# A change to a kernel

A Trainium2 kernel in Tile for eight cores. Each change is traced through the code before it is run; then its result is given, and at the end why.

## The inputs

From the reference program:

~~~python
D_MODEL = 2048
BATCH = 1
SEQ = 512
DEPTH = 1
CTX_LEN = 256
GRID_W = 64
HEAD_DIM = 128
DA_HEADS = 8
DA_HALF = HEAD_DIM // 2
MLA_HEADS = 8
MLA_NOPE = 128
MLA_ROPE = 64
MLA_V = 128
Q_RANK = 384
KV_RANK = 256
ROPE_DIM = 64
ROPE_BASE = 10000.0
D_FF = 5632
CONV_W = 3
N_MOD = 6
EPS = 1e-6
Q_BLOCK = 128
DA_WIDTH = DA_HEADS * HEAD_DIM
MLA_WIDTH = MLA_HEADS * MLA_V
MIX_WIDTH = DA_WIDTH + MLA_WIDTH
MLA_QK = MLA_NOPE + MLA_ROPE
IN_WIDTH = 3 * DA_WIDTH + Q_RANK + KV_RANK + MLA_ROPE
DA_SCALE = 1.0 / math.sqrt(DA_HALF)
MLA_SCALE = 1.0 / math.sqrt(MLA_QK)
kernel_name = "hybrid_diffattn_mla_convffn_dit_layer"
_drawn_inputs = setup_float32
def setup_float32(seed: int = 0) -> dict:
    key = jax.random.key(0)
    ks = jax.random.split(key, 24)
    f32 = jnp.float32
    def nrm(k, shape, fan_in, gain=1.0):
        return (gain * fan_in ** -0.5) * jax.random.normal(k, shape, f32)
    def gain(k, shape):
        return 1.0 + 0.05 * jax.random.normal(k, shape, f32)
    L = DEPTH
    return {
        "x": jax.random.normal(ks[0], (BATCH, SEQ, D_MODEL), f32),
        "c": jax.random.normal(ks[1], (BATCH, D_MODEL), f32),
        "ctx": jax.random.normal(ks[2], (BATCH, CTX_LEN, D_MODEL), f32),
        "c_ctx": jax.random.normal(ks[3], (D_MODEL,), f32),
        "w_ada": nrm(ks[4], (L, D_MODEL, N_MOD * D_MODEL), D_MODEL, 0.5),
        "b_ada": 0.02 * jax.random.normal(ks[5], (L, N_MOD * D_MODEL), f32),
        "norm1_w": gain(ks[6], (L, D_MODEL)),
        "w_in": nrm(ks[7], (L, D_MODEL, IN_WIDTH), D_MODEL),
        "q_norm_w": gain(ks[8], (L, Q_RANK)),
        "kv_norm_w": gain(ks[9], (L, KV_RANK)),
        "w_uq": nrm(ks[10], (L, Q_RANK, MLA_HEADS * MLA_QK), Q_RANK),
        "w_ukv": nrm(ks[11], (L, KV_RANK, MLA_HEADS * (MLA_NOPE + MLA_V)), KV_RANK),
        "lambda_q1": 0.1 * jax.random.normal(ks[12], (L, DA_HALF), f32),
        "lambda_k1": 0.1 * jax.random.normal(ks[13], (L, DA_HALF), f32),
        "lambda_q2": 0.1 * jax.random.normal(ks[14], (L, DA_HALF), f32),
        "lambda_k2": 0.1 * jax.random.normal(ks[15], (L, DA_HALF), f32),
        "subln_w": gain(ks[16], (L, HEAD_DIM)),
        "w_o": nrm(ks[17], (L, MIX_WIDTH, D_MODEL), MIX_WIDTH),
        "norm2_w": gain(ks[18], (L, D_MODEL)),
        "w_up": nrm(ks[19], (L, D_MODEL, 2 * D_FF), D_MODEL),
        "conv_w": nrm(ks[20], (L, CONV_W, D_FF), CONV_W),
        "conv_b": 0.02 * jax.random.normal(ks[21], (L, D_FF), f32),
        "w_down": nrm(ks[22], (L, D_FF, D_MODEL), D_FF),
        "final_w": gain(ks[23], (D_MODEL,)),
    }
def setup_float32(seed=0):
    import zlib
    import numpy as np
    out = dict(_drawn_inputs(seed))
    spreads = {}
    factors = {'norm1_w': 8.0,
     'q_norm_w': 8.0,
     'kv_norm_w': 8.0,
     'w_uq': 3.329,
     'lambda_q1': 7.862,
     'lambda_k1': 3.184,
     'lambda_q2': 64.0,
     'lambda_k2': 7.039,
     'subln_w': 6.104,
     'norm2_w': 3.615,
     'conv_b': 8.0}
    for name, (base, spread) in spreads.items():
        noise = np.random.default_rng([zlib.crc32(name.encode()), seed]).standard_normal(out[name].shape)
        drawn = base * np.exp(spread * noise) if base else spread * noise
        out[name] = __import__('jax').numpy.asarray(drawn.astype(out[name].dtype))
    for name, factor in factors.items():
        out[name] = (out[name] * factor).astype(out[name].dtype)
    return out
def setup_inputs():
    return {k: jnp.asarray(v).astype(jnp.bfloat16) for k, v in setup_float32(0).items()}
~~~

## The kernel

This version passes the check below. Parts that the changes do not touch are left out, as marked.

~~~python
import math
import numpy as np
import concourse.bass as bass
from concourse import mybir
from concourse.masks import make_identity
AF = mybir.ActivationFunctionType
ALU = mybir.AluOpType
AX = mybir.AxisListType
ET = mybir.EngineType
BF = mybir.dt.bfloat16
F32 = mybir.dt.float32
F16 = mybir.dt.float16
GROUPS = [list(range(8))]
W8 = ("core_a", "core_b", "hbm")
D = 2048
KC = 16
EPS = 1e-6
FF = 704
LAMBDA_INIT = 0.8 - 0.6 * math.exp(0.0)
DA_SCALE = 1.0 / 8.0
# ... lines 21 to 45 left out
def kernel(tc, ins, outs):
# ... lines 47 to 49 left out
    cst_d = nc.inline_tensor(np.ascontiguousarray(_rope_tables()).astype(np.float16), name="k_const_tables")
# ... lines 51 to 58 left out
    ):
        def psA(shape, dt=F32, name="pA"):
            return ps.tile(shape, dt, name=name, tag="A", bufs=4)
        def psS(shape, dt=F32, name="pS"):
            return ps.tile(shape, dt, name=name, tag="S", bufs=2)
# ... lines 64 to 67 left out
        def send(cc, i, dst, src, pat, mode="repeat", **kw):
            red = mode == "reduce"
            inc = cc.remote_dma_broadcast_einops(dst, src, remote_sem=cc.sems[i], **{mode: pat}, **kw)
            cc.wait_inc(cc.sems[i], inc, acquire=[dst], acquire_for_writing=[src] if red else [])
# ... lines 72 to 75 left out
        def big(dst, src, depth=3):
            i = nc.sync.dma_start(dst, src)
            if len(loads) >= depth:
                tc.add_manual_dep(
                    i.ins,
                    loads[-depth].ins.name,
                    mybir.DependencyInfo(mybir.DependencyClass.Sync, mybir.DependencyReason.DATA),
                    reason="load pacing",
                )
            loads.append(i)
            return i
# ... lines 87 to 97 left out
        wc = sb.tile([128, KC, FF], BF, name="wc", tag="T2")
        def load_c(k0, k1, eng=None):
            src = ins["w_in"][0, k0 * 128 : k1 * 128, 3072:3776].rearrange("(k p) n -> p k n", p=128)
            if eng is None:
                big(wc[:, k0:k1, :], src)
            else:
                eng.dma_start(wc[:, k0:k1, :], src)
        rowsA = sb.tile([32, 128], BF, name="rowsA")
        load_c(0, 2, nc.scalar)
        pid = nc.sync.partition_id()
        nc.scalar.dma_start(rowsA[0:16, :], ins["c"][0, :].rearrange("(k f) -> k f", f=128))
        nc.scalar.dma_start(rowsA[16:32, :], ins["c_ctx"].rearrange("(k f) -> k f", f=128))
        ident = sb.tile([128, 128], BF, name="ident")
        make_identity(nc, ident[:])
        ident16 = sb.tile([128, 128], F16, name="ident16")
        nc.vector.tensor_copy(ident16[:], ident[:])
# ... lines 114 to 121 left out
        for v in range(2):
            t = sb.tile([128, KC, 256], BF, name=f"wada1_{v}", tag="ada", bufs=4)
            for h in range(2):
                big(
                    t[:, h * 8 : h * 8 + 8, :],
                    ins["w_ada"][0, h * 1024 : h * 1024 + 1024, bass.ds(pid * 256 + v * D, 256)].rearrange(
                        "(k p) n -> p k n", p=128
                    ),
                )
                if v == 0 and h == 0:
                    nc.sync.dma_start(xo[0:64, :], ins["x"][0, bass.ds(pid * 64, 64), :])
                    nc.scalar.dma_start(xo[64:96, :], ins["ctx"][0, :, :])
# ... lines 134 to 151 stand in the diff
        adaG = sb.tile([128, 8, 8], F32, name="adaG")
# ... lines 153 to 159 stand in the diff
        junk = wk.tile([128, D], BF, name="junk", tag="part", bufs=3)
        ssx = sb.tile([128, 2], F32, name="ssx")
        CA = 1152
        nc.scalar.activation(junk[0:96, 0:CA], xo[:, 0:CA], AF.Square, accum_out=ssx[0:96, 0:1])
        nc.vector.scalar_tensor_tensor(
            junk[0:96, CA:D], xo[:, CA:D], 1.0, xo[:, CA:D], op0=ALU.mult, op1=ALU.mult, accum_out=ssx[0:96, 1:2]
        )
        nc.vector.tensor_tensor(ssx[0:96, 0:1], ssx[0:96, 0:1], ssx[0:96, 1:2], op=ALU.add)
        rx = rstd_of(ssx[0:96, 0:1], float(D), 96)
        xn = wk.tile([96, D], F16, name="xn", tag="part", bufs=3)
        xnT = []
        for h in range(2):
            nc.vector.tensor_scalar(
                xn[:, h * 1024 : h * 1024 + 1024], xo[:, h * 1024 : h * 1024 + 1024], rx[0:96], None, op0=ALU.mult
            )
        siluA = sb.tile([32, 128], F16, name="siluA")
        nc.vector.scalar_tensor_tensor(siluA[:], thA[:], 1.0, rowsA[:], op0=ALU.add, op1=ALU.mult)
        for h in range(2):
            tp = psA([128, 8, 128], F16, name="xtp")
            for k in range(8):
                kk = h * 8 + k
                nc.tensor.transpose(tp[:, k, 0:96], xn[:, kk * 128 : kk * 128 + 128], ident16[0:96, 0:96])
            t = sb.tile([128, 8, 96], F16, name=f"xnT{h}")
            if h == 0:
                nc.vector.tensor_copy(t[:], tp[:, :, 0:96])
# ... lines 185 to 191 stand in the diff
        nc.vector.tensor_scalar(cT[:].rearrange("p q k -> p (q k)"), cps[:], 0.5, None, op0=ALU.mult)
        aps = psA([128, 4, 2], name="aps")
        for v in range(2):
            for j in range(2):
                o = aps[:, v * 2 + j, :]
                for k in range(KC):
                    nc.tensor.matmul(
                        o, lhsT=wada1[v][:, k, j * 128 : j * 128 + 128], rhs=cT[:, :, k], start=(k == 0), stop=False
                    )
                nc.tensor.matmul(
                    o, lhsT=bada[0:1, v, j * 128 : j * 128 + 128], rhs=ones[0:1, 0:2], start=False, stop=True
                )
# ... lines 204 to 238 stand in the diff
        adaV = adaG[:].rearrange("p r (v j q) -> p v q r j", v=2, j=2, q=2)
        aM = sb.tile([128, 2, KC], F32, name="aM")
        for q in range(2):
            nc.vector.scalar_tensor_tensor(
# ... lines 243 to 299 stand in the diff
            t1 = wk.tile([128, 512], F32, name="rp1", tag="part", bufs=3)
            t2 = wk.tile([128, 512], F32, name="rp2", tag="part", bufs=3)
# ... lines 302 to 326 stand in the diff
            s = psS([128, 768], name="scD")
            sl = slice(i * 64, i * 64 + 64)
            for lo, hi in ((0, 512), (512, 768)):
                nc.tensor.matmul(s[:, lo:hi], lhsT=qT[sl, q0 : q0 + 128], rhs=kT[sl, lo:hi], start=True, stop=True)
            st_["D", t, i] = soft(s, "ab"[i])
        def soft(s, name):
            nm = wk.tile([128, 1], F32, name="nm" + name)
            nc.vector.tensor_reduce(nm[:], s[:], op=ALU.max, axis=AX.X, negate=True)
            P = wk.tile([128, 768], BF, name="P" + name, tag="P", bufs=4)
            sm = wk.tile([128, 1], F32, name="sm" + name)
            nc.scalar.activation(P[:], s[:], AF.Exp, bias=nm[:], scale=1.0, accum_out=sm[:])
            return P, sm
        def keys_major(P):
            tp = psA([128, 6, 128], BF, name="ptp")
            for i in range(6):
                nc.tensor.transpose(tp[:, i, :], P[:, i * 128 : i * 128 + 128], ident[:])
# ... lines 343 to 347 left out
        def combine_da(t):
            (P1, s1), (P2, s2) = st_["D", t, 0], st_["D", t, 1]
            cf = wk.tile([128, 1], F32, name="cf")
            nc.vector.reciprocal(cf[:], s2[:])
            nc.vector.scalar_tensor_tensor(cf[:], cf[:], neglam[:], s1[:], op0=ALU.mult, op1=ALU.mult)
            Wc = wk.tile([128, 768], BF, name="Wc", tag="Wn")
            nc.vector.scalar_tensor_tensor(Wc[:], P2[:], cf[:], P1[:], op0=ALU.mult, op1=ALU.add)
            e1 = wk.tile([128, 1], F32, name="e1")
            nc.vector.tensor_scalar(e1[:], s1[:], s1[:], EPS, op0=ALU.mult, op1=ALU.mult)
            st_["C", t] = Wc, e1
        def flip_da(t):
            st_["F", t] = keys_major(st_["C", t][0])
        def flop_da(t):
            st_["W", t] = keys_out(st_["F", t], "d")
        def values_da(t):
            WT, e1 = st_["W", t], st_["C", t][1]
            po = psA([128, 128], name="po")
            for i in range(6):
                nc.tensor.matmul(po[:], lhsT=WT[:, i, :], rhs=V[:, i, :], start=i == 0, stop=i == 5)
            jk = wk.tile([128, 128], BF, name="jk", bufs=1)
            so = wk.tile([128, 1], F32, name="so")
            nc.scalar.activation(jk[:], po[:], AF.Square, accum_out=so[:])
            st_["po", t] = po, rstd_of(so[:], 128.0, 128, bias=e1[:])
        def norm_da(t):
            po, ro = st_["po", t]
            ob = wk.tile([128, 128], BF, name="ob")
            nc.vector.tensor_scalar(ob[:], po[:], ro[:], None, op0=ALU.mult)
            st_["O", t] = ob
        def mix_da(t):
            pt = psA([128, 128], BF, name="ot")
            nc.tensor.transpose(pt[:], st_["O", t][:], ident[:])
            mT = wk.tile([128, 128], BF, name="mTd", bufs=4)
            nc.scalar.activation(mT[:], pt[:], AF.Copy, scale=subs[:])
            st_["md", t] = mT
        def score_mla(t):
            q0 = t * 128
            qn, qr, kn, kr, _ = st_["mla"]
            s = psS([128, 768], name="scM")
            for lo, hi in ((0, 512), (512, 768)):
                nc.tensor.matmul(s[:, lo:hi], lhsT=qn[:, q0 : q0 + 128], rhs=kn[:, lo:hi], start=True, stop=False)
                nc.tensor.matmul(s[:, lo:hi], lhsT=qr[:, q0 : q0 + 128], rhs=kr[:, lo:hi], start=False, stop=True)
            st_["M", t] = soft(s, "m")
        def prob_mla(t):
            P, s = st_["M", t]
            r = wk.tile([128, 1], F32, name="rm")
            nc.vector.reciprocal(r[:], s[:])
            Pm = wk.tile([128, 768], BF, name="Pm", tag="Wn")
            nc.vector.tensor_scalar(Pm[:], P[:], r[:], None, op0=ALU.mult)
            st_["Pm", t] = Pm
        def flip_mla(t):
            st_["Fm", t] = keys_major(st_["Pm", t])
        def flop_mla(t):
            st_["Wm", t] = keys_out(st_["Fm", t], "m")
        def values_mla(t):
            WT, Vm = st_["Wm", t], st_["mla"][4]
# ... lines 403 to 409 stand in the diff
            md, mm = st_["md", t], st_["mm", t]
            wop = wk.tile([128, D], BF, name="part", tag="part", bufs=3)
            for n in range(4):
                p = psA([128, 512], name="wops")
                sl = slice(n * 512, n * 512 + 512)
                nc.tensor.matmul(p[:], lhsT=md[:], rhs=wo[:, 0, sl], start=True, stop=False)
                nc.tensor.matmul(p[:], lhsT=mm[:], rhs=wo[:, 1, sl], start=False, stop=True)
                nc.scalar.copy(wop[:, sl], p[:])
            rs = wk.tile([128, 256], BF, name="rs")
            reduce_scatter(rs[:], wop[:], "rs")
            st_["rs", t] = rs
        def c_stats():
            ssc = sb.tile([128, 2], F32, name="ssc")
            nc.scalar.activation(junk2[0:96, 0:384], cps0[:], AF.Square, accum_out=ssc[0:96, 0:1])
            nc.scalar.activation(junk2[0:96, 384:640], cps1[:, 0:256], AF.Square, accum_out=ssc[0:96, 1:2])
            ms = wk.tile([128, 2], F32, name="msc", bufs=1)
            nc.scalar.activation(ms[0:96, 0:1], ssc[0:96, 0:1], AF.Identity, bias=epsb[0:96, 1:2], scale=192.0 / 384.0)
            nc.scalar.activation(ms[0:96, 1:2], ssc[0:96, 1:2], AF.Identity, bias=epsb[0:96, 0:1], scale=1.0 / 256.0)
            rc = wk.tile([128, 2], F32, name="rc", bufs=1)
            nc.gpsimd.tensor_tensor(rc[0:96], ms[0:96], mhalf[0:96].to_broadcast([96, 2]), op=ALU.pow)
            st_["rc"] = rc
        def c_norm():
            rc = st_["rc"]
            cN = sb.tile([96, 704], F16, name="cN", tag="T6")
            nc.vector.scalar_tensor_tensor(
                cN[:, 0:384], cps0[:], rc[0:96, 0:1], lnb[:, 0:384], op0=ALU.mult, op1=ALU.mult
            )
            nc.vector.scalar_tensor_tensor(
                cN[:, 384:640], cps1[:, 0:256], rc[0:96, 1:2], lnb[:, 384:640], op0=ALU.mult, op1=ALU.mult
            )
            nc.scalar.copy(cN[:, 640:704], cps1[:, 256:320])
            ctp = psA([128, 512], F16, name="ctp")
            for i in range(3):
                nc.tensor.transpose(
                    ctp[:, i * 64 : i * 64 + 64], cN[0:64, i * 128 : i * 128 + 128], ident16[0:64, 0:64]
                )
            for i in range(2):
                nc.tensor.transpose(
                    ctp[:, 192 + i * 96 : 288 + i * 96], cN[:, 384 + i * 128 : 512 + i * 128], ident16[0:96, 0:96]
                )
            nc.tensor.transpose(ctp[0:64, 384:480], cN[:, 640:704], ident16[0:96, 0:96])
# ... lines 451 to 461 stand in the diff
        def mla_proj():
            GC = st_["GC"]
            p = psA([128, 512], name="qrps")
            for k in range(3):
                nc.tensor.matmul(
                    p[0:64, :], lhsT=wuq[:, k, 128:192], rhs=GC[:, :, k * 64 : k * 64 + 64], start=k == 0, stop=k == 2
                )
            qrr = wk.tile([64, 512], F16, name="qrr", tag="rt", bufs=3)
            nc.scalar.copy(qrr[:], p[0:64, :])
            kr = sb.tile([64, 768], F16, name="kr")
            krr = wk.tile([64, 512], F16, name="krr", tag="rt", bufs=3)
            nc.vector.tensor_copy(krr[:].rearrange("p (r t) -> p r t", r=8), GC[0:64, :, 384:448])
            nc.gpsimd.tensor_copy(kr[:, 512:768].rearrange("p (r t) -> p r t", r=8), GC[0:64, :, 448:480])
            kn = sb.tile([128, 768], F16, name="kn")
            for lo, n, o in ((0, 64, 0), (64, 32, 512)):
                p = psA([128, 512], name="knps")
                for k in range(2):
                    b = 192 + k * 96 + lo
                    nc.tensor.matmul(
                        p[:, 0 : 8 * n], lhsT=wukv[:, k, 0:128], rhs=GC[:, :, b : b + n], start=k == 0, stop=k == 1
                    )
                nc.scalar.copy(kn[:, o : o + 8 * n], p[:, 0 : 8 * n])
            qr = sb.tile([64, 512], F16, name="qr")
            rope(kr[:, 0:512], krr[:], 64)
            rope(qr[:], qrr[:], 64)
            qn = sb.tile([128, 512], F16, name="qn")
            p = psA([128, 512], name="qnps")
            for k in range(3):
                nc.tensor.matmul(p[:], lhsT=wuq[:, k, 0:128], rhs=GC[:, :, k * 64 : k * 64 + 64], start=k == 0, stop=k == 2)
            nc.scalar.copy(qn[:], p[:])
            cks = sb.tile([128, 2, 768], F16, name="cks", tag="T6")
            for k in range(2):
                b = 192 + k * 96
                nc.gpsimd.tensor_copy(cks[:, k, 0:512].rearrange("p (r t) -> p r t", r=8), GC[:, :, b : b + 64])
                nc.gpsimd.tensor_copy(cks[:, k, 512:768].rearrange("p (r t) -> p r t", r=8), GC[:, :, b + 64 : b + 96])
# ... lines 497 to 499 left out
        def mla_values(cks):
            Vm = st_["mla"][4]
            for i0, i1 in ((0, 4), (4, 6)):
                p = psA([128, 512], name="vmps")
                for i in range(i0, i1):
                    for k in range(2):
                        nc.tensor.matmul(
                            p[:, (i - i0) * 128 : (i - i0) * 128 + 128],
                            lhsT=cks[:, k, i * 128 : i * 128 + 128],
                            rhs=wukv[:, k, 128:256],
                            start=k == 0,
                            stop=k == 1,
                        )
                nc.scalar.copy(Vm[:, i0:i1, :].rearrange("p i v -> p (i v)"), p[:, 0 : (i1 - i0) * 128])
        def ada_rest(vs, dram):
# ... lines 515 to 538 left out
            src = dram[:, :, :].rearrange("r v f -> r (v f)").unsqueeze(0).to_broadcast([16, 8, n * 128])
            nc.sync.dma_start(vb[:, vs[0] : vs[-1] + 1, :].rearrange("p v f -> p (v f)"), src)
        def ada_fold():
            nc.vector.scalar_tensor_tensor(a2b[:], vb[:, 2, :], 1.0, nb[:, 0, :], op0=ALU.add, op1=ALU.mult)
        def ada_last():
            nc.vector.tensor_scalar(vb[:, 3, :], vb[:, 3, :], 0.5, None, op0=ALU.mult)
        X2 = sb.tile([128, 4, 256], F32, name="X2")
        def row_sums(src, name):
            j2 = wk.tile([128, 256], BF, name="j2", bufs=1)
            ss = wk.tile([128, 1], F32, name="ss" + name)
            nc.scalar.activation(j2[:], src, AF.Square, accum_out=ss[:])
            p = psA([128, 1], name="stat")
            nc.tensor.matmul(p[:], lhsT=blk, rhs=ss[:], start=True, stop=True)
            return p
        def norm2_stats(t):
            x2 = X2[:, t, :]
            nc.gpsimd.tensor_tensor(x2, st_["rs", t][:], vb[:, 0, :], op=ALU.mult)
            nc.gpsimd.tensor_tensor(x2, x2, xr[:, t, :], op=ALU.add)
# ... lines 557 to 559 left out
        def norm2_share(t):
            dst = GH[t // 2][:, t % 2]
            with opened([dst], stream="gh") as cc:
                r = st_["hr", t]
                h2 = wk.tile([128, 256], F32, name="h2", tag="x3")
                nc.vector.scalar_tensor_tensor(h2[:], X2[:, t, :], r[:], a2b[:], op0=ALU.mult, op1=ALU.mult)
                h2b = wk.tile([128, 256], BF, name="h2b")
                nc.vector.tensor_tensor(h2b[:], h2[:], vb[:, 1, :], op=ALU.add)
                pt = psA([128, 2, 128], BF, name="h2t")
                for j in range(2):
                    nc.tensor.transpose(pt[:, j, :], h2b[:, j * 128 : j * 128 + 128], ident[:])
                hs = wk.tile([128, 8, 2, 16], BF, name="hs")
                for j in range(2):
# ... lines 573 to 579 stand in the diff
            w = hi - lo
            t1 = wk.tile([128, 257], F32, name="cv")
            nc.vector.tensor_scalar(
                t1[0:n, 0:w],
                gb[0:n, m, lo : lo + w],
                tap(1, m, n),
                tap(0, m, n),
                op0=ALU.mult,
                op1=ALU.add,
            )
            for j in (1, 2):
                nc.vector.scalar_tensor_tensor(
                    t1[0:n, 0:w],
                    gb[0:n, m, lo + j : lo + j + w],
                    tap(1 + j, m, n),
                    t1[0:n, 0:w],
                    op0=ALU.mult,
                    op1=ALU.add,
                )
            th = wk.tile([128, 257], F32, name="th")
            nc.scalar.activation(th[0:n, 0:w], t1[0:n, 0:w], AF.Tanh, scale=0.5)
            st_["gate", h, m] = t1, th, lo, hi, n
        def gate_mul(h, m):
            t1, th, lo, hi, n = st_["gate", h, m]
            w = hi - lo
            sg = wk.tile([128, 257], BF, name="sg")
            nc.vector.scalar_tensor_tensor(
                sg[0:n, 0:w], th[0:n, 0:w], 1.0, t1[0:n, 0:w], op0=ALU.add, op1=ALU.mult
            )
            nc.vector.tensor_tensor(aT[0:n, m, lo:hi], sg[0:n, 0:w], ub[0:n, m, lo:hi], op=ALU.mult)
            if m == 5:
                nc.vector.tensor_copy(aT[64:128, m, lo:hi], aT[0:64, m, lo:hi])
        def up(h, m):
            c0 = h * 256
            src = GH[h][:].rearrange("p t r c -> p (t r) c")
# ... lines 615 to 635 left out
        def down(t, mid=None):
            dn = wk.tile([128, D], BF, name="part2", tag="part", bufs=3)
            ts = slice(t * 128, t * 128 + 128)
            for pair in range(2):
# ... lines 640 to 655 left out
                nc.scalar.copy(dn[:, pair * 1024 : pair * 1024 + 512], P[0][:])
# ... lines 657 to 662 left out
        def last_stats(t):
            x3 = wk.tile([128, 256], F32, name="x3", tag="x3")
            nc.vector.tensor_tensor(x3[:], st_["y", t][:], vb[:, 3, :], op=ALU.mult)
            nc.vector.tensor_tensor(x3[:], x3[:], X2[:, t, :], op=ALU.add)
            st_["f", t] = x3, row_sums(x3[:], "f")
        def last_share(t):
            x3, p = st_["f", t]
            og = wk.tile([128, 8, 256], BF, name="og", tag="part", bufs=3)
            with opened([og[:]], stream="gh") as cc:
                r = rstd_of(p[:], float(D), 128)
                ob = wk.tile([128, 256], BF, name="fin")
                nc.vector.scalar_tensor_tensor(ob[:], x3[:], r[:], nb[:, 1, :], op0=ALU.mult, op1=ALU.mult)
# ... lines 675 to 678 left out
        wo = sb.tile([128, 2, D], BF, name="wo")
        wada2 = []
        def load_ada(v):
            t = sb.tile([128, KC, 256], BF, name=f"wada2_{v}", tag="ada", bufs=4)
            for a, b in ((0, 6), (6, 11), (11, 16)):
                big(
                    t[:, a:b, :],
                    ins["w_ada"][0, a * 128 : b * 128, bass.ds(pid * 256 + (v + 2) * D, 256)].rearrange(
                        "(k p) n -> p k n", p=128
# ... lines 688 to 698 stand in the diff
                xr[:, t, :],
                ins["x"][0, bass.ds(pid * 16 + t * 128, 16), :].rearrange("t (c f) -> (t c) f", f=256),
            )
        nb = sb.tile([128, 2, 256], BF, name="nb")
        for i, src in enumerate((ins["norm2_w"][0, :], ins["final_w"])):
            v = src.rearrange("(c f) -> c f", f=256)
            nc.sync.dma_start(nb[:, i, :], v.unsqueeze(0).to_broadcast([16, 8, 256]))
        wg = sb.tile([128, KC, FF], BF, name="wg", tag="T4")
        wu = sb.tile([128, KC, 768], BF, name="wu", tag="T3")
        vb = sb.tile([128, 4, 256], BF, name="vb")
        a2b = sb.tile([128, 256], F32, name="a2b")
        def load_up(c0, c1, ks, both=(0, 1)):
            for i in both:
                W, off = ((wg, 0), (wu, 5632))[i]
                for a, b in zip(ks, ks[1:]):
                    big(
                        W[:, a:b, c0:c1],
                        ins["w_up"][0, a * 128 : b * 128, bass.ds(pid * FF + off + c0, c1 - c0)].rearrange(
                            "(k p) n -> p k n", p=128
# ... lines 718 to 803 stand in the diff
        nc.gpsimd.tensor_copy(wu[:, :, 704:768], wg[:, :, 640:704])
        load_ada(3)
        wd = sb.tile([128, 6, D], BF, name="wd", tag="T2")
        up(0, 0)
# ... lines 808 to 825 left out
        for m in range(5):
            big(wd[:, m, :], ins["w_down"][0, m * 128 : m * 128 + 128, :])
        for i in range(2):
            big(wd[i * 64 : i * 64 + 64, 5, :], ins["w_down"][0, 640:704, :])
# ... lines 830 to 848 left out
~~~

## The check

Each version is built for the chip and then run in the instruction-level simulator with its race detector on. The run must end, and the outputs must be finite and agree with the reference within bounds. A version can fail by a data race, a semaphore race, a deadlock, NaN or inf, wrong values, a read of memory that it has not written, or a refusal by the build. The simulator fills memory that was never written with NaN and refuses most reads of bytes that still belong to an earlier tile. Tile gives a tile its slot at its first write; tiles of one tag take their slots in the order in which the code first writes them, while other ready work may be reordered; a deadlock over slots is found when the kernel is built.

## Change 1, to the kernel above

~~~diff
--- before.py
+++ after.py
@@ -134,18 +134,15 @@
             wada1.append(t)
         bada = sb.tile([1, 6, 256], BF, name="bada")
         nc.sync.dma_start(bada[:], ins["b_ada"].rearrange("o (v n) -> o v n", v=6)[:, :, bass.ds(pid * 256, 256)])
-        rowsB = sb.tile([41, 128], BF, name="rowsB")
-        nc.vector.memset(rowsB[:], 0.0)
-        for r0, r1, w, src in (
-            (0, 16, 128, ins["norm1_w"][0, :].rearrange("(k f) -> k f", f=128)),
-            (16, 17, 128, ins["subln_w"][:, :]),
-            (17, 22, 128, ins["conv_b"][0, 0:640].rearrange("(k f) -> k f", f=128)),
-            (22, 37, 128, ins["conv_w"][0, :, 0:640].rearrange("j (k f) -> j k f", f=128)),
-            (37, 38, 64, ins["conv_b"][:, 640:704]),
-            (38, 41, 64, ins["conv_w"][0, :, 640:704]),
-        ):
-            nc.scalar.dma_start(rowsB[r0:r1, 0:w], src)
-        NQ = 2
+        rowsN = sb.tile([16, 128], BF, name="rowsN")
+        nc.sync.dma_start(rowsN[:], ins["norm1_w"][0, :].rearrange("(k f) -> k f", f=128))
+        lnb = wk.tile([96, 640], BF, name="lnb", tag="Wn")
+        for r in range(1, 8):
+            load_c(2 * r, 2 * r + 2)
+            if r == 3:
+                nc.sync.dma_start(lnb[:, 0:384], ins["q_norm_w"][0, :].partition_broadcast(96))
+                nc.sync.dma_start(lnb[:, 384:640], ins["kv_norm_w"][0, :].partition_broadcast(96))
+        NQ = 4
         KQ = KC // NQ
         G_t = sb.tile([128, NQ, 8, KQ, 96], F16, name="G", tag="T4")
         G = [G_t[:, i] for i in range(NQ)]
@@ -153,7 +150,7 @@
         first = opened([*G, adaG[:]], sems=NQ + 1)
         cc = first.__enter__()
         def send_rows(i):
-            src = xnT[i][:]
+            src = xnT[i // 2][:, (i % 2) * KQ : (i % 2) * KQ + KQ, :]
             send(cc, i, G[i].rearrange("p r k t -> p r (k t)"), src.rearrange("p k t -> p (k t)"), "R p f -> S p R f")
         thA = sb.tile([32, 128], F32, name="thA")
         nc.scalar.activation(thA[:], rowsA[:], AF.Tanh, scale=0.5)
@@ -185,7 +182,6 @@
             else:
                 nc.scalar.copy(t[:], tp[:, :, 0:96])
             xnT.append(t)
-        send_rows(0)
         cps = psA([128, 32], F16, name="cps")
         nc.tensor.transpose(cps[:], siluA[:], ident16[0:32, 0:32])
         cT = sb.tile([128, 2, KC], F16, name="cT")
@@ -204,35 +200,44 @@
         adaS = sb.tile([128, 8], F32, name="adaS")
         nc.vector.tensor_copy(adaS[:], aps[:].rearrange("p a q -> p (a q)"))
         send(cc, NQ, adaG[:], adaS[:], "R p f -> S p R f")
-        rps = psA([128, 41], BF, name="rps")
-        nc.tensor.transpose(rps[:], rowsB[:], ident[0:41, 0:41])
-        rT = sb.tile([128, 41], F32, name="rT")
-        nc.vector.tensor_copy(rT[:], rps[:])
+        rps = psA([128, 16], BF, name="rps")
+        nc.tensor.transpose(rps[:], rowsN[:], ident[0:16, 0:16])
+        n1T = sb.tile([128, 16], F32, name="n1T")
+        nc.vector.tensor_copy(n1T[:], rps[:])
         wqkv = sb.tile([128, KC, 3, 128], BF, name="wqkv", tag="T5")
-        for h in range(4):
+        def load_qkv(h):
             for s in range(3):
                 big(
                     wqkv[:, h * 4 : h * 4 + 4, s, :],
-                    ins["w_in"][
-                        0, h * 512 : (h + 1) * 512, bass.ds(pid * 128 + s * 1024, 128)
-                    ].rearrange("(k p) n -> p k n", p=128),
+                    ins["w_in"][0, h * 512 : (h + 1) * 512, bass.ds(pid * 128 + s * 1024, 128)].rearrange(
+                        "(k p) n -> p k n", p=128
+                    ),
                     depth=4,
                 )
-        cst = sb.tile([128, 1152], F16, name="cst")
-        big(cst[:], cst_d[:, :])
-        cosT, sinT, rotT = cst[:, 0:512], cst[:, 512:1024], cst[:, 1024:1152]
-        for h in range(1, 8):
-            load_c(h * 2, h * 2 + 2)
-        lnb = wk.tile([96, 640], BF, name="lnb", tag="Wn")
-        nc.sync.dma_start(lnb[:, 0:384], ins["q_norm_w"][0, :].partition_broadcast(96))
-        nc.sync.dma_start(lnb[:, 384:640], ins["kv_norm_w"][0, :].partition_broadcast(96))
-        lamv = sb.tile([128, 4, 64], BF, name="lamv")
-        for i, n in enumerate(("lambda_q1", "lambda_k1", "lambda_q2", "lambda_k2")):
-            nc.sync.dma_start(lamv[:, i, :], ins[n][0, :].partition_broadcast(128))
+        load_qkv(0)
+        load_qkv(1)
         wuq = sb.tile([128, 3, 192], BF, name="wuq")
         big(wuq[:], ins["w_uq"][0, :, :].rearrange("(k p) n -> p k n", p=128))
         wukv = sb.tile([128, 2, 256], BF, name="wukv")
         big(wukv[:], ins["w_ukv"][0, :, :].rearrange("(k p) n -> p k n", p=128))
+        load_qkv(2)
+        cst = sb.tile([128, 1152], F16, name="cst")
+        big(cst[:], cst_d[:, :])
+        cosT, sinT, rotT = cst[:, 0:512], cst[:, 512:1024], cst[:, 1024:1152]
+        load_qkv(3)
+        lamv = sb.tile([128, 4, 64], BF, name="lamv")
+        for i, n in enumerate(("lambda_q1", "lambda_k1", "lambda_q2", "lambda_k2")):
+            nc.sync.dma_start(lamv[:, i, :], ins[n][0, :].partition_broadcast(128))
+        rowsB = sb.tile([25, 128], BF, name="rowsB")
+        nc.vector.memset(rowsB[:], 0.0)
+        for r0, r1, w, src in (
+            (16, 17, 128, ins["subln_w"][:, :]),
+            (17, 22, 128, ins["conv_b"][0, 0:640].rearrange("(k f) -> k f", f=128)),
+            (22, 37, 128, ins["conv_w"][0, :, 0:640].rearrange("j (k f) -> j k f", f=128)),
+            (37, 38, 64, ins["conv_b"][:, 640:704]),
+            (38, 41, 64, ins["conv_w"][0, :, 640:704]),
+        ):
+            nc.sync.dma_start(rowsB[r0 - 16:r1 - 16, 0:w], src)
         blk_t = sb.tile([128, 128], F32, name="blk")
         big(blk_t[:], blk_d[:, :])
         blk = blk_t[:]
@@ -243,57 +248,75 @@
                 aM[:, q, :].rearrange("p (r j) -> p r j", j=2),
                 adaV[:, 1, q],
                 1.0,
-                rT[:, 0:16].rearrange("p (r j) -> p r j", j=2),
+                n1T[:].rearrange("p (r j) -> p r j", j=2),
                 op0=ALU.add,
                 op1=ALU.mult,
             )
         sM = sb.tile([128, 2, KC], F32, name="sM")
         nc.gpsimd.tensor_copy(sM[:].rearrange("p q (r j) -> p q r j", j=2), adaV[:, 0])
-        send_rows(1)
-        first.__exit__(None, None, None)
-        hT = sb.tile([128, KC, 768], F16, name="hT", tag="T3")
+        send_rows(0)
         hO = sb.tile([128, KC, 96], F16, name="hO", tag="T6")
-        for i in range(NQ):
+        cps0 = psA([96, 384], name="cps0")
+        cps1 = psA([96, 320], name="cps1")
+        for k in range(KC):
             for q, (lo, n) in enumerate(((0, 64), (64, 32))):
-                dst = hO[:, i * KQ : i * KQ + KQ, lo : lo + n]
-                av = aM[:, q, i * KQ : i * KQ + KQ].unsqueeze(2).to_broadcast([128, KQ, n])
-                sv = sM[:, q, i * KQ : i * KQ + KQ].unsqueeze(2).to_broadcast([128, KQ, n])
-                nc.gpsimd.tensor_tensor(dst, xnT[i][:, :, lo : lo + n], av, op=ALU.mult)
-                nc.gpsimd.tensor_tensor(dst, dst, sv, op=ALU.add)
-        qps = psA([128, 512], name="qps")
-        kps = psS([128, 768], name="kps")
-        vps = psS([128, 768], name="vps")
-        for k in range(KC):
-            for q, (lo, n, o) in enumerate(((0, 64, 0), (64, 32, 512))):
                 nc.vector.tensor_scalar(
-                    hT[:, k, o : o + 8 * n].rearrange("p (r t) -> p r t", r=8),
-                    G[k // KQ][:, :, k % KQ, lo : lo + n],
+                    hO[:, k, lo : lo + n],
+                    xnT[k // 8][:, k % 8, lo : lo + n],
                     aM[:, q, k : k + 1],
                     sM[:, q, k : k + 1],
                     op0=ALU.mult,
                     op1=ALU.add,
                 )
             st, sp = k == 0, k == KC - 1
-            nc.tensor.matmul(qps[:], lhsT=wqkv[:, k, 0, :], rhs=hT[:, k, 0:512], start=st, stop=sp)
-            nc.tensor.matmul(kps[:, 0:512], lhsT=wqkv[:, k, 1, :], rhs=hT[:, k, 0:512], start=st, stop=sp)
-            nc.tensor.matmul(kps[:, 512:768], lhsT=wqkv[:, k, 1, :], rhs=hT[:, k, 512:768], start=st, stop=sp)
-            for i in range(6):
-                nc.tensor.matmul(
-                    vps[:, i * 128 : i * 128 + 128],
-                    lhsT=hT[:, k, i * 128 : i * 128 + 128],
-                    rhs=wqkv[:, k, 2, :],
-                    start=st and i in (0, 4),
-                    stop=sp and i in (3, 5),
-                )
-        qraw = wk.tile([128, 512], F16, name="qraw", tag="rt", bufs=3)
-        nc.scalar.activation(qraw[:], qps[:], AF.Copy, scale=DA_SCALE)
-        kraw = wk.tile([128, 512], F16, name="kraw", tag="rt", bufs=3)
-        nc.vector.tensor_copy(kraw[:], kps[:, 0:512])
+            nc.tensor.matmul(cps0[:], lhsT=hO[:, k, :], rhs=wc[:, k, 0:384], start=st, stop=sp)
+            nc.tensor.matmul(cps1[:], lhsT=hO[:, k, :], rhs=wc[:, k, 384:704], start=st, stop=sp)
+        tick = sb.tile([128, 2], F32, name="tick")
+        nc.gpsimd.tensor_copy(tick[:, 0:1], hO[:, 3, 95:96])
+        send_rows(1)
+        nc.gpsimd.tensor_copy(tick[:, 1:2], hO[:, 15, 95:96])
+        send_rows(2)
+        send_rows(3)
+        first.__exit__(None, None, None)
+        hT = sb.tile([128, KC, 768], F16, name="hT", tag="T3")
+        qps = psA([128, 512], name="qps")
+        kps = psA([128, 512], name="kps")
+        vps = psS([128, 1024], name="vps")
+        def qkv(k0, k1):
+            for k in range(k0, k1):
+                for q, (lo, n, o) in enumerate(((0, 64, 0), (64, 32, 512))):
+                    nc.vector.tensor_scalar(
+                        hT[:, k, o : o + 8 * n].rearrange("p (r t) -> p r t", r=8),
+                        G[k // KQ][:, :, k % KQ, lo : lo + n],
+                        aM[:, q, k : k + 1],
+                        sM[:, q, k : k + 1],
+                        op0=ALU.mult,
+                        op1=ALU.add,
+                    )
+                st, sp = k == 0, k == KC - 1
+                nc.tensor.matmul(qps[:], lhsT=wqkv[:, k, 0, :], rhs=hT[:, k, 0:512], start=st, stop=sp)
+                nc.tensor.matmul(kps[:], lhsT=wqkv[:, k, 1, :], rhs=hT[:, k, 0:512], start=st, stop=sp)
+                for i in range(6):
+                    nc.tensor.matmul(
+                        vps[:, i * 128 : i * 128 + 128],
+                        lhsT=hT[:, k, i * 128 : i * 128 + 128],
+                        rhs=wqkv[:, k, 2, :],
+                        start=st and i in (0, 4),
+                        stop=sp and i == 3,
+                    )
+                nc.tensor.matmul(vps[:, 768:1024], lhsT=wqkv[:, k, 1, :], rhs=hT[:, k, 512:768], start=False, stop=sp)
         kT = sb.tile([128, 768], F16, name="kT")
-        nc.scalar.copy(kT[:, 512:768], kps[:, 512:768])
         V = sb.tile([128, 6, 128], BF, name="V")
-        nc.scalar.copy(V[:].rearrange("p i v -> p (i v)"), vps[:])
         qT = sb.tile([128, 512], F16, name="qT")
+        def qkv_out():
+            qraw = wk.tile([128, 512], F16, name="qraw", tag="rt", bufs=3)
+            nc.scalar.activation(qraw[:], qps[:], AF.Copy, scale=DA_SCALE)
+            kraw = wk.tile([128, 512], F16, name="kraw", tag="rt", bufs=3)
+            nc.vector.tensor_copy(kraw[:], kps[:])
+            nc.scalar.copy(kT[:, 512:768], vps[:, 768:1024])
+            rope(qT[:], qraw[:], 128)
+            rope(kT[:, 0:512], kraw[:], 128)
+            nc.scalar.copy(V[:].rearrange("p i v -> p (i v)"), vps[:, 0:768])
         def rope(dst, raw, rows):
             pr = psA([128, 512], name="ropeps")
             nc.tensor.matmul(pr[0:rows, :], lhsT=rotT[0:rows, 0:rows], rhs=raw, start=True, stop=True)
@@ -302,25 +325,23 @@
             nc.gpsimd.tensor_tensor(t1[0:rows, :], raw, cosT[0:rows, :], op=ALU.mult)
             nc.vector.tensor_tensor(t2[0:rows, :], pr[0:rows, :], sinT[0:rows, :], op=ALU.mult)
             nc.vector.tensor_tensor(dst, t1[0:rows, :], t2[0:rows, :], op=ALU.add)
-        cps0 = psA([96, 384], name="cps0")
-        cps1 = psA([96, 320], name="cps1")
-        def c_gemm(k0, k1):
-            for k in range(k0, k1):
-                st, sp = k == 0, k == KC - 1
-                nc.tensor.matmul(cps0[:], lhsT=hO[:, k, :], rhs=wc[:, k, 0:384], start=st, stop=sp)
-                nc.tensor.matmul(cps1[:], lhsT=hO[:, k, :], rhs=wc[:, k, 384:704], start=st, stop=sp)
+        rT = sb.tile([128, 25], F32, name="rT")
         lprod = sb.tile([128, 2, 64], F32, name="lprod")
         lsum = sb.tile([128, 2], F32, name="lsum")
-        for i in range(2):
-            nc.gpsimd.tensor_tensor(lprod[:, i, :], lamv[:, 2 * i, :], lamv[:, 2 * i + 1, :], op=ALU.mult)
-        nc.vector.tensor_reduce(lsum[:], lprod[:], op=ALU.add, axis=AX.X)
-        nc.scalar.activation(lsum[:], lsum[:], AF.Exp)
         neglam = sb.tile([128, 1], F32, name="neglam")
-        nc.vector.scalar_tensor_tensor(
-            neglam[:], lsum[:, 1:2], -LAMBDA_INIT, lsum[:, 0:1], op0=ALU.add, op1=ALU.subtract
-        )
         subs = sb.tile([128, 1], F32, name="subs")
-        nc.vector.tensor_scalar(subs[:], rT[:, 16:17], 1.0 - LAMBDA_INIT, None, op0=ALU.mult)
+        def lam_rows():
+            rps2 = psA([128, 25], BF, name="rps2")
+            nc.tensor.transpose(rps2[:], rowsB[:], ident[0:25, 0:25])
+            nc.vector.tensor_copy(rT[:], rps2[:])
+            for i in range(2):
+                nc.gpsimd.tensor_tensor(lprod[:, i, :], lamv[:, 2 * i, :], lamv[:, 2 * i + 1, :], op=ALU.mult)
+            nc.vector.tensor_reduce(lsum[:], lprod[:], op=ALU.add, axis=AX.X)
+            nc.scalar.activation(lsum[:], lsum[:], AF.Exp)
+            nc.vector.scalar_tensor_tensor(
+                neglam[:], lsum[:, 1:2], -LAMBDA_INIT, lsum[:, 0:1], op0=ALU.add, op1=ALU.subtract
+            )
+            nc.vector.tensor_scalar(subs[:], rT[:, 0:1], 1.0 - LAMBDA_INIT, None, op0=ALU.mult)
         st_ = {}
         def score_da(t, i):
             q0 = t * 128
@@ -403,7 +424,7 @@
             po = psA([128, 128], name="pom")
             for i in range(6):
                 nc.tensor.matmul(po[:], lhsT=Vm[:, i, :], rhs=WT[:, i, :], start=i == 0, stop=i == 5)
-            mT = wk.tile([128, 128], BF, name="mTm")
+            mT = wk.tile([128, 128], BF, name="mTm", bufs=4)
             nc.scalar.copy(mT[:], po[:])
             st_["mm", t] = mT
         def out_proj(t):
@@ -451,11 +472,11 @@
             st_["ctp"] = ctp
         def c_share():
             ctp = st_["ctp"]
-            cT2 = sb.tile([128, 480], F16, name="cT2", tag="xnT0")
+            cT2 = wk.tile([128, 480], F16, name="cT2", tag="rt", bufs=3)
             nc.vector.memset(cT2[64:128, 384:480], 0.0)
             nc.vector.tensor_copy(cT2[:, 0:384], ctp[:, 0:384])
             nc.vector.tensor_copy(cT2[0:64, 384:480], ctp[0:64, 384:480])
-            GC = sb.tile([128, 8, 480], F16, name="GC", tag="T5")
+            GC = sb.tile([128, 8, 480], F16, name="GC", tag="ada", bufs=4)
             with opened([GC[:]], stream="c") as cc:
                 send(cc, 0, GC[:], cT2[:], "R p f -> S p R f")
             st_["GC"] = GC
@@ -573,7 +594,7 @@
                     nc.vector.tensor_copy(hs[:, :, j, :], pt[:, j, :].rearrange("p (t c) -> p c t", c=8))
                 send(cc, 0, dst, hs[:].rearrange("p c j t -> p (c j t)"), "R p f -> S p R f")
         def tap(j, m, n):
-            c = 17 + j * 5 + m if m < 5 else 37 + j
+            c = 1 + j * 5 + m if m < 5 else 21 + j
             return rT[0:n, c : c + 1]
         def conv_gate(h, m, n):
             lo, hi = (0, 255) if h == 0 else (255, 512)
@@ -688,11 +709,6 @@
                     ),
                 )
             wada2.append(t)
-        load_ada(0)
-        for i in range(2):
-            big(wo[:, i, :], ins["w_o"][0, bass.ds(pid * 128 + i * 1024, 128), :])
-        load_ada(1)
-        load_ada(2)
         xr = sb.tile([128, 4, 256], BF, name="xr")
         for t in range(4):
             nc.sync.dma_start(
@@ -718,86 +734,91 @@
                         ),
                     )
         junk2 = wk.tile([128, 640], BF, name="junk2", tag="P", bufs=4)
+        c_stats()
+        c_norm()
+        c_share()
+        load_ada(0)
+        for i in range(2):
+            big(wo[:, i, :], ins["w_o"][0, bass.ds(pid * 128 + i * 1024, 128), :])
+        load_ada(1)
+        load_ada(2)
         load_up(0, 256, (0, 6, 11, 16))
         load_up(256, FF, (0, 3, 6, 9, 12, 16), (0,))
-        c_gemm(0, 5)
-        rope(qT[:], qraw[:], 128)
-        rope(kT[:, 0:512], kraw[:], 128)
-        c_gemm(5, 13)
+        qkv(0, 8)
+        cks = mla_proj()
+        qkv(8, 12)
+        lam_rows()
+        mla_values(cks)
+        score_mla(0)
+        qkv(12, 16)
+        qkv_out()
+        prob_mla(0)
+        flip_mla(0)
+        score_mla(1)
+        flop_mla(0)
         score_da(0, 0)
+        values_mla(0)
+        prob_mla(1)
+        flip_mla(1)
         score_da(0, 1)
-        c_gemm(13, KC)
-        c_stats()
+        flop_mla(1)
+        score_mla(2)
+        values_mla(1)
+        combine_da(0)
+        flip_da(0)
         score_da(1, 0)
-        combine_da(0)
-        c_norm()
+        prob_mla(2)
+        flip_mla(2)
+        flop_da(0)
+        values_da(0)
         score_da(1, 1)
-        flip_da(0)
-        c_share()
-        flop_da(0)
+        flop_mla(2)
+        norm_da(0)
+        values_mla(2)
+        mix_da(0)
         combine_da(1)
-        values_da(0)
-        score_da(2, 0)
         flip_da(1)
-        norm_da(0)
-        score_da(2, 1)
+        score_mla(3)
+        out_proj(0)
         flop_da(1)
         values_da(1)
-        mix_da(0)
-        combine_da(2)
-        cks = mla_proj()
+        score_da(2, 0)
+        prob_mla(3)
         norm_da(1)
-        flip_da(2)
-        score_mla(0)
-        flop_da(2)
+        flip_mla(3)
+        score_da(2, 1)
         mix_da(1)
-        values_da(2)
-        mla_values(cks)
-        score_mla(1)
-        prob_mla(0)
-        norm_da(2)
-        flip_mla(0)
-        score_da(3, 0)
-        flop_mla(0)
-        prob_mla(1)
-        values_mla(0)
-        flip_mla(1)
-        mix_da(2)
-        out_proj(0)
-        score_da(3, 1)
-        flop_mla(1)
-        values_mla(1)
+        flop_mla(3)
         out_proj(1)
+        values_mla(3)
         GH = [sb.tile([128, 2, 8, 256], BF, name=f"GH{h}", tag="ada", bufs=4) for h in range(2)]
         gu = sb.tile([128, 6, 1026], BF, name="gu", tag="T5")
         gb, ub = gu[:, :, 0:514], gu[:, :, 514:1026]
         aT = sb.tile([128, 6, 512], BF, name="aT", tag="ada", bufs=4)
+        combine_da(2)
+        flip_da(2)
+        score_da(3, 0)
         ada_rest((0, 1, 2), vec_d)
         load_up(256, FF, (0, 3, 6, 9, 12, 16), (1,))
+        flop_da(2)
+        values_da(2)
+        score_da(3, 1)
+        norm_da(2)
         combine_da(3)
+        mix_da(2)
         flip_da(3)
-        score_mla(2)
-        flop_da(3)
-        values_da(3)
-        prob_mla(2)
-        norm_da(3)
-        flip_mla(2)
-        mix_da(3)
         ada_fold()
         norm2_stats(0)
-        score_mla(3)
-        flop_mla(2)
+        flop_da(3)
+        out_proj(2)
         norm2_rstd(0)
-        values_mla(2)
+        values_da(3)
         norm2_stats(1)
         norm2_share(0)
-        prob_mla(3)
+        norm_da(3)
         norm2_rstd(1)
-        flip_mla(3)
-        out_proj(2)
+        mix_da(3)
         norm2_share(1)
-        flop_mla(3)
-        values_mla(3)
         out_proj(3)
         nc.vector.memset(gb[:, :, 0:1], 0.0)
         nc.vector.memset(gb[:, :, 513:514], 0.0)
~~~

### Trace

1. The hunks, in order.
 - Hunk 1: `rowsB` (41 rows) becomes `rowsN` [16,128]. `lnb` and the `wc` loads move up. `NQ` goes from 2 to 4, so `KQ` = 4.
 - Hunk 2: `send_rows(i)` takes quarter slices of `xnT[i // 2]`.
 - Hunk 3: the early `send_rows(0)` goes.
 - Hunk 4: `n1T` is new. `load_qkv` is split, and `cst`, `lamv` and a 25-row `rowsB` move.
 - Hunk 5: `hO` moves to the Vector engine with the `cps0`/`cps1` matmuls inline. `tick` and four sends follow. The QKV work becomes `qkv(k0,k1)`, `kps` moves to tag A, and `vps` grows to 1024 columns.
 - Hunk 6: `c_gemm` goes and `lam_rows` defers the lambda work.
 - Hunks 7 to 9: `mTm` gets 4 buffers, `cT2` goes to "rt", `GC` goes to "ada", and `tap` columns shift.
 - Hunks 10 and 11: `load_ada(0..2)` and `wo` move later, and the call order is rewritten.

2. Sends. With `NQ` = 4, `G_t` is [128,4,8,4,96] F16, which is 4·8·4·96·2 = 24576 bytes, the same as before. Trip i=0 takes `xnT[0][:, 0:4, :]`, i=1 takes `xnT[0][:, 4:8, :]`, and i=3 takes `xnT[1][:, 4:8, :]`. Each slice is 4·96 = 384 contiguous elements, matching `G[i]` viewed as 8 × 384. `opened([*G, adaG[:]], sems=NQ + 1)` gives semaphores 0 to 4, and adaG uses index `NQ` = 4. No two sends share one. The body of `opened` is left out.

3. Small rows. Is every column of `rT` still right? `rows r0 - 16` puts `subln_w` at 0, `conv_b` at 1 to 5, `conv_w` at 6 to 20, and the tails at 21 and 22 to 24. `tap(0,0)` gives 1, `tap(3,4)` gives 1+15+4 = 20, and `tap(3,5)` gives 24. `subs` reads column 0. The memset covers the half rows, and `rT` is written in `lam_rows()` before `mix_da(0)` and before any `tap`. The indices agree.

4. Hunk 5 arithmetic. `hO[:, k, lo:lo+n]` has both ranges 0:64 and 64:96 written before the matmul at the same k. `cps0` is 384 fp32 = 1536 bytes and `cps1` is 1280 bytes, one bank each. `tick[:, 0:1]` reads `hO[:, 3, 95:96]`, SBUF to SBUF, which is legal on GpSimd.

5. `vps` is 1024 fp32 = 4096 bytes, two banks. At k=0, `start=st and i in (0, 4)` clears bank 0 at i=0 and bank 1 at i=4. Is the unstarted first write at columns 768:1024 stale? The Trainium skill's PSUM page says `first_mm` clears the bits of the whole bank and that a later matmul without it overwrites where the bit is clear. It is issued after i=4 on an in-order matmul stream, so at k=0 it overwrites; at k=7 it adds; at k=15 it stops. Closed by `start=False` following i=4.

6. PSUM slots. Tag A has 4 buffers and tag S has 2 of two banks each, eight banks in all. First writes in tag A go `cps0`, `cps1`, `ctp`, then `qps` and `kps` in `qkv(0, 8)`. `cps0`/`cps1` are last read in `c_norm`, before `qps`. During `mla_proj`, `qps` and `kps` hold two slots and the other two serve `qrps`, `knps`, `ropeps` and `qnps`, each copied out promptly. In tag S, `vps` holds one and `scM` of `score_mla(0)` the other. The PSUM slots do not lock by themselves.

7. Tag "ada", 4 buffers: `wada1_0`, `wada1_1`, `GC`, `wada2_0`, then `wada2_1` and `wada2_2` reuse the `wada1` slots. `GC` is 8·480·2 = 7680 bytes within 8192 and is freed after `mla_proj`. `GH[0]` then has a slot. Tag "rt", 3 buffers: `cT2` at 960 bytes fits with `qrr` and `krr`, and is released after its send.

8. Tags T3 and T4. `hT = sb.tile([128, KC, 768], F16, name="hT", tag="T3")` shares T3 with `wu = sb.tile([128, KC, 768], BF, name="wu", tag="T3")`, and `G` shares T4 with `wg`. Which of `hT` and `wu` is written first in the code? In the old code the inline k loop wrote `hT` before any `load_up` call. Now `hT` is written only inside `qkv`, whose first call `qkv(0, 8)` stands after
 `load_up(0, 256, (0, 6, 11, 16))`
 `load_up(256, FF, (0, 3, 6, 9, 12, 16), (0,))`.
 The first of these runs `for i in both` over (0, 1): three DMAs into `wg` (k 0:6, 6:11, 11:16), then three into `wu[:, 0:6, 0:256]` and on. So the first write of `wu` precedes the first write of `hT`, although the `tile()` call of `hT` comes first.

9. Could T3 hold both tiles? The pool's default count stands in a left-out line. The tagged tiles and other `sb` tiles bound it: `wd` 24576, `hT` 24576, `G` 24576, `gu` 12312, `cks` 3072, `wo` 8192, `X2` 4096 and `xo` 4096 bytes already come to 105496. Two buffers each would be 210992, plus 32768 for "ada" with its own count: 243760. The Trainium skill's SBUF page gives 224 KiB = 229376 active, so the passing kernel cannot have two. T3 has one slot.

10. The chain with one slot. By first-write order `wu` takes T3 before `hT`. `hT` can be written only once `wu` is released, after its last read in `up`. `up` reads `GH`, filled by `norm2_share`, which needs `st_["rs", t]` from `out_proj(t)`, which needs `md` from `mix_da`, hence `score_da`, hence `qT` from `qkv_out`, hence matmuls on `hT`. So `hT` waits for `wu`, and `wu` waits for `hT`.

11. Does T4 break or add to it? The first `wg` DMA needs T4, held by `G` until the Vector reads `G[k // KQ]` in `qkv(12, 16)`. The paced `wu` loads follow the `wg` loads through `loads[-depth]`. So `wu` waits for `wg`, which waits for `G`, read only while writing `hT`, which stands behind `wu`. This second ring closes even before `wu` is filled. Letting `hT` overtake `wu` would need the first writes of one tag to swap, which slot assignment does not do.

12. Weighing. The send quarters, the row shifts, the `vps` bits, the PSUM slots and the "ada" order hold. The T3 order does not: two of its tiles wait for each other on every schedule, met while slots are assigned during the build. The forecast is a deadlock over slots, ahead of any value check.

Verdict before the run: it deadlocks (chance of passing: 7 in 100).

### Result

The version deadlocked.

~~~text
concourse.bass_interp.DeadlockException: Deadlock detected!
Tile wg_411 (needed by I-459, InstDMACopy from kernel.py::77) is waiting for a slot of tag 'T4' of pool 'sb' (bufs=1); all of that tag's slots are held by G_149.
If the tiles on a line above must be live at the same time, raise bufs= for their tag or give some of them another tag.
Core 0, ins I-460, InstDMACopy from kernel.py::77 deadlocked waiting for instruction I-459, InstDMACopy from kernel.py::77 to start in instruction I-460
Core 0, ins I-461, InstDMACopy from kernel.py::77 deadlocked waiting for instruction I-460, InstDMACopy from kernel.py::77 to start in instruction I-461
Core 0, ins I-465, InstDMACopy from kernel.py::77 deadlocked waiting for instruction I-464, InstDMACopy from kernels/tile_own_76e05a62
~~~

## Trying a fix

Steps 8 to 11 found this fault. `wg_411` needed by I-459 and held back by `G_149` is step 11's T4 wait; step 10 closes it through T3. A repair must write `hT` before `wu` and read `G` before `wg`, so both early `load_up` calls follow `qkv(12, 16)`.

~~~diff
--- before.py
+++ after.py
@@ -743,6 +743,4 @@
         load_ada(1)
         load_ada(2)
-        load_up(0, 256, (0, 6, 11, 16))
-        load_up(256, FF, (0, 3, 6, 9, 12, 16), (0,))
         qkv(0, 8)
         cks = mla_proj()
@@ -752,4 +750,6 @@
         score_mla(0)
         qkv(12, 16)
+        load_up(0, 256, (0, 6, 11, 16))
+        load_up(256, FF, (0, 3, 6, 9, 12, 16), (0,))
         qkv_out()
         prob_mla(0)
~~~

`hT` now takes T3 first, and the last reads of `G` and `hT` precede the loads that reuse T4 and T3, so neither slot waits on later work. The tile sizes stay as they were. The first deadlock may have hidden a fault in the four sends, in the bank that `vps` shares with the context keys, or in left-out lines that rely on the old order; the printed counts of tags A, P, rt and ada hold. Chance of passing: 80 in 100.

The patched version passed the check.

The pass confirms that the new place of the two `load_up` calls ends the deadlock and that it hid no second fault that the check reports; the patched version was not run on a chip. The patch cures the fault for the check. It gives up only the early place of those calls: `wg` could not load before the last read of `G` anyway. "must write `hT` before `wu`" holds while the two share the one slot of T3, but "read `G` before `wg`" is stricter in code order: a place after `qkv(0, 8)` would also write `hT` first, though no run tried it.

## Why change 1 failed

Tile gives a slot at a tile's first write, takes the tiles of one tag in code order, and frees a slot only after its holder's last use; the place of a `tile()` call does not count. The inline k loop protected these lines before the change: it wrote `hT` and read `G` ahead of every `load_up` call. Moving that work into `qkv` and calling it only after two `load_up` calls took the protection away.

On a chip. The build stops while the instructions are being ordered, so no program exists and nothing reaches a chip.

The trace in hindsight. Steps 8 to 11 decided it. Step 1 puts four sends after `tick`; only three follow it, since `send_rows(0)` stands before the `hO` loop. Step 9's totals are right: its eight figures sum to 105496, twice that is 210992, and 243760 with "ada". One figure was a guess, since `xo`'s allocation is left out; without it the total is still 235568, above 229376. The other seven tiles pass no `bufs=`, so the sum does exclude a pool default of two. The message prints the count for T4; T3's count is not printed there, but its printed tiles pass no `bufs=` either. Step 2 rests partly on the left-out body of `opened`, and step 10 on left-out lines of `up`. The patched version keeps the four sends, `n1T`, the 1024-column `vps`, the shifted `tap` columns and the order of first writes in "ada", so the check accepts them together.

To carry over. When inline work becomes a function called later, list for each tag with fewer slots than tiles the first writes in the new code order. Then check that no tile waits for a slot whose holder's last use itself depends on the waiting tile, directly or through another tag or the order of the loads. The holder's last read may stand later in the code if neither it nor anything it needs waits for that tile in any way, say by data, through a tag's slots or the order of its first writes, or behind the waiting write in a fixed order on one engine.
